# A change to a kernel

A Trainium2 kernel in raw Bass. Each change is traced through the code before it is run; then its result is given, and at the end why.

## The inputs

From the reference program:

~~~python
D_MODEL = 2048
BATCH = 1
SEQ = 256
DEPTH = 2
SB_WIDTH = D_MODEL // 2
SB_HEAD_DIM = 128
SB_HEADS = SB_WIDTH // SB_HEAD_DIM
QBLOCK = 128
RW_WIDTH = D_MODEL - SB_WIDTH
RW_HEAD_DIM = 64
RW_HEADS = RW_WIDTH // RW_HEAD_DIM
RW_DECAY_LORA = 64
RW_A_LORA = 64
RW_V_LORA = 32
RW_GATE_LORA = 160
RW_LNX_EPS = 64e-5
RW_KK_EPS = 1e-12
GDN_K_HEADS = 16
GDN_V_HEADS = 32
GDN_HEAD_DIM = 128
GDN_KEY_WIDTH = GDN_K_HEADS * GDN_HEAD_DIM
GDN_VAL_WIDTH = GDN_V_HEADS * GDN_HEAD_DIM
GDN_CONV_CH = 2 * GDN_KEY_WIDTH + GDN_VAL_WIDTH
GDN_CONV = 4
GDN_CHUNK = 64
GDN_NORM_EPS = 1e-6
GDN_QK_EPS = 1e-6
D_FF = 4 * D_MODEL
DN_ALPHA = (2 * DEPTH) ** 0.25
DN_BETA = (8 * DEPTH) ** -0.25
LN_EPS = 1e-5
N_EVEN = (DEPTH + 1) // 2
N_ODD = DEPTH // 2
EV_A_COLS = 3 * SB_WIDTH
EV_B_COLS = 3 * RW_WIDTH + RW_DECAY_LORA + RW_A_LORA + RW_GATE_LORA
EV_IN = EV_A_COLS + EV_B_COLS
OD_IN = GDN_CONV_CH + GDN_VAL_WIDTH + 2 * GDN_V_HEADS
~~~

The reference program's inputs, by name, type and shape:

~~~text
x: float32 [1, 256, 2048]
ev_w_in: float32 [1, 2048, 6432]
ev_shift: float32 [1, 3360]
ev_w0: float32 [1, 1024]
ev_w_up: float32 [1, 64, 1024]
ev_a0: float32 [1, 1024]
ev_a_up: float32 [1, 64, 1024]
ev_g_up: float32 [1, 160, 1024]
ev_k_k: float32 [1, 1024]
ev_k_a: float32 [1, 1024]
ev_r_k: float32 [1, 16, 64]
ev_lnx_g: float32 [1, 1024]
ev_lnx_b: float32 [1, 1024]
vres_w_down: float32 [0, 2048, 32]
vres_shift: float32 [0, 32]
vres_v0: float32 [0, 1024]
vres_v_up: float32 [0, 32, 1024]
ev_w_out: float32 [1, 2048, 2048]
od_w_in: float32 [1, 2048, 12352]
od_conv: float32 [1, 4, 8192]
od_a_log: float32 [1, 32]
od_dt_bias: float32 [1, 32]
od_norm_w: float32 [1, 128]
od_w_out: float32 [1, 4096, 2048]
ln1_g: float32 [2, 2048]
ln1_b: float32 [2, 2048]
mlp_w1: float32 [2, 2048, 8192]
mlp_w2: float32 [2, 8192, 2048]
ln2_g: float32 [2, 2048]
ln2_b: float32 [2, 2048]
~~~

## The kernel

This version passes the check below. Parts that the changes do not touch are left out, as marked.

~~~python
from contextlib import ExitStack
import concourse.bass as bass
from concourse import mybir
F32 = mybir.dt.float32
F32R = mybir.dt.float32r
ALU = mybir.AluOpType
ACT = mybir.ActivationFunctionType
P = 128
D = 2048
T = 256
KT = D // P
TT = T // P
UK = 2
UNITS = KT // UK
RING = 4
LAND = 4
WIDE = 512
NARROW = 384
GROUPS = 8
FF = 4 * D
FG = FF // D
# ... lines 22 to 28 left out
P_OUT0 = P_GROUPS0 + 2 * GROUPS
P_MLP0 = P_OUT0 + 4
P_L1 = P_MLP0 + 8 * FG
P_OUT1A = P_L1 + 3 * 5
P_L1B = P_OUT1A + 4
P_OUT1B = P_L1B + 3 * 3
P_MLP1 = P_OUT1B + 4
PANELS = P_MLP1 + 8 * FG
B_OUT0 = P_OUT0
B_MLP0 = B_OUT0 + 8
B_L1 = B_MLP0 + 8 * FG
B_OUT1A = B_L1 + 3 * 5
B_L1B = B_OUT1A + 4
B_OUT1B = B_L1B + 3 * 3
B_MLP1 = B_OUT1B + 8
HOPS0 = (3, 3, 1, 2, 2, 1) + 20 * (1,)
HOPS0Z = HOPS0[:-1] + (4,)
HOPS_LORA = 16 * (1,)
HOPS1S = (3, 3, 3, 3, 3, 2, 3) + 14 * (1,) + (3, 2, 3, 3, 3)
HOPS1W = HOPS1S[:21] + (3, 2, 2, 2, 3, 2)
HOPS_SOLO = 12 * (4,)
HOPS_GATES = 8 * (2,) + (5,) + 9 * (3,)
# ... lines 51 to 56 stand in the diff
C_SHARED = 608
C0_BIG, C0_TRI, C0_BO, C0_BO64, C0_RW, C0_RST = 0, 384, 512, 640, 768, 896
C0_N = 1152
C1_GM, C1_SL = 0, 256
C1_N = 384
WS = 53215 - 36864 - C_SHARED - 32 - 6 * KT + (UNITS - LAND) * UK * WIDE - 2048 - 192
class Steps:
    def __init__(self, eng, sem):
        self.eng, self.sem, self.total, self.n, self.base, self.per = eng, sem, 0, 0, 0, None
    def enter(self, i, per):
        self.base, self.per, self.n = i * per + self.total, per, 0
# ... lines 68 to 70 left out
    def settle(self):
        self.eng.wait_ge(self.sem, self.base + self.n)
# ... lines 73 to 75 left out
        self.base, self.n, self.per = self.total, 0, None
# ... lines 77 to 85 left out
def interleave(mixer, hops, units, one, ends, hook, ahead, begun=False, late=None, u0=0,
               wait=None):
    if not begun:
        for u in range(LEAD):
            one(u0 + u)
    wait = wait or (1 if mixer else 2)
    hops = hops if mixer else units * (1,)
    for y in range(len(hops) + wait + 1):
        if mixer and y < len(hops):
            next(mixer)
        for u in range(units):
            if hop_of(2 * u, 2 * units, hops) == y and (ahead or u + LEAD < units):
                one(u0 + u + LEAD)
        for j, e in enumerate(ends):
            after = y - hop_of(2 * e + 1, 2 * units, hops) - wait
            if after in (0, 1):
                hook(j, after)
    if mixer:
        assert next(mixer, "over") == "over"
    if late:
        late()
def then(*parts):
    for part in parts:
        yield from (None for _ in range(part)) if isinstance(part, int) else part
# ... lines 110 to 116 left out
def trunk(nc, stop, x, xt, w384, w512, wba, consts, c0, c1, prm0, lora, conv, rows1, normw, ln, lnt, out):
    ctx = ExitStack()
    with ctx:
# ... lines 120 to 122 left out
        def S(name):
            if name not in sems:
                sems[name] = ctx.enter_context(nc.semaphore(name))
            return sems[name]
# ... lines 127 to 129 left out
        xres = sb("xres", [P, TT, D])
        aT = sb("aT", [P, KT, 2, T], F32R)
        aTh, aTl = aT[:, :, 0, :], aT[:, :, 1, :]
        hTh = sb("hTh", [P, KT, T], F32R)
# ... lines 134 to 137 left out
        lnT = sb("lnT", [P, 3, 2, KT])
        UTf = sb("utf", [P, 2, TT, 4, P], F32R)
        SLr = sb("slr", [P, P + 64], F32R)
        ppf, mpf = (ctx.enter_context(nc.psum_tensor(name, [P, 4 * WIDE], F32)) for name in ("pp", "mp"))
        pp, mp = ([a[:, b * 2 * WIDE:(b + 1) * 2 * WIDE] for b in range(2)] for a in (ppf, mpf))
        mb = [mpf[:, b * WIDE:(b + 1) * WIDE] for b in range(4)]
        quad = (ppf, mpf)
        ring = (*pp, *mp)
# ... lines 146 to 151 left out
        eps_ln, eps_lnx, eps_kk, eps_l2, ln_qs, ln_decay = (small[:, j:j + 1] for j in range(6))
        xstage = xres[:, :, :].rearrange("p t d -> p (t d)")
        mv = small[:, 8:12].rearrange("p (t s) -> p t s", t=TT)
        rstd = small[:, 12:14]
# ... lines 156 to 158 left out
        stats = lay(TT * 4 * 6).rearrange("p (t c s) -> p t c s", t=TT, c=4)
        hid = lay(2 * WIDE)
        scaled_x = [r2(hid[:, i * WIDE:(i + 1) * WIDE], a=UK) for i in range(2)]
# ... lines 162 to 166 left out
        k0 = lay(C0_N)
# ... lines 168 to 241 left out
        gates = lay(7 * 64).rearrange("p (s c h) -> p s c h", s=7, c=TT)
# ... lines 243 to 261 left out
        def _(sp):
            sp.dma_start(xstage[:, 0:WIDE], xt[:, 0:WIDE]).then_inc(S("x_in0"), 16)
            def load(n, src, width):
                for q in range(UNITS):
                    sp.wait_ge(S("lo_ready"), n * UNITS + (q + 1 + UNITS - LAND))
                    sp.dma_start(raw[:, q % LAND, :, 0:width], src[:, q, :, :]).then_inc(S(f"landed{q % LAND}"), 16)
            with sp.Fori(0, P_OUT0) as i:
                load(i, w384[bass.ds(i * UNITS, UNITS)].rearrange("q p k c -> p q k c"), NARROW)
            with sp.Fori(0, 4 if stop == 1 else PANELS - P_OUT0) as i:
                load(i + P_OUT0, w512[bass.ds(i * UNITS, UNITS)].rearrange("q p k c -> p q k c"), WIDE)
# ... lines 272 to 278 stand in the diff
        def _(pool):
            def load_ln(k):
                pool.wait_ge(S("ws_free"), k + 1)
                pool.dma_start(lng, ln[2 * k:2 * k + 1, :].partition_broadcast(P)).then_inc(S("ln_in"), 16)
                pool.dma_start(lnb, ln[2 * k + 1:2 * k + 2, :].partition_broadcast(P)).then_inc(S("ln_in"), 16)
            pool.wait_ge(S("x_in1"), 16)
            for n in (3, 4):
                lo, hi = X_PIECES[n]
                pool.dma_start(xstage[:, lo * WIDE:hi * WIDE], xt[:, lo * WIDE:hi * WIDE]).then_inc(S(f"x_in{n}"), 16)
# ... lines 288 to 290 left out
            pool.dma_start(k0, c0).then_inc(S("masks_in"), 16)
            pool.dma_start(lnT[:, :, :, :], lnt.rearrange("p (k s c) -> p k s c", k=3, s=2)).then_inc(S("masks_in"), 16)
            pool.wait_ge(S("xlo"), 8)
            pool.dma_start(xres[:, :, :], x.rearrange("(t p) d -> p t d", p=P)).then_inc(S("residual_in"), 16)
# ... lines 295 to 308 left out
            load_ln(3)
        @block.tensor
        def _(pe):
# ... lines 312 to 318 stand in the diff
                if half != 1:
                    pe.wait_ge(S("lo_ready"), n * UNITS + (u + 1 + UNITS))
                if ready is not None and half != 1:
                    pe.wait_ge(S("hid_ready"), ready)
                slot = u % RING
                halves = (0, 1) if half is None else (half,)
                for j in range(TT if mode == "A" else width // P):
                    for kk in halves:
                        k = ks[kk]
                        c = slice(j * P, (j + 1) * P)
                        if mode == "E":
# ... lines 330 to 332 left out
                            last = mm(o[:, 0:T], wl[:, slot, kk, c], ah[:, k, :], start=False, stop=end and kk == 1,
                                      skip_group_check=True)
                            continue
                        if mode == "B":
# ... lines 337 to 339 left out
                            opens = first is not None and kk == 0 and j % 2 == 0
                        else:
                            o = ring[buf][:, j * WIDE:(j + 1) * WIDE]
                            pairs = [(ah[:, k, c], wh[:, slot, kk, :]), (ah[:, k, c], wl[:, slot, kk, :]),
                                     (al[:, k, c], wh[:, slot, kk, :])]
                            opens = first is not None and kk == 0
# ... lines 346 to 358 stand in the diff
                for t in range(TT):
                    c = slice(t * P, (t + 1) * P)
                    for u, buf, ks, first, opens, ends in units:
                        if t == 0:
                            if first is not None:
                                pe.wait_ge(S("evacuated"), first)
                            pe.wait_ge(S("lo_ready"), n * UNITS + (u + 1 + UNITS))
                        o = ring[buf][:, t * WIDE:(t + 1) * WIDE]
                        for kk, k in enumerate(ks):
                            slot = u % RING
                            for m, (lhs, rhs) in enumerate(((ah[:, k, c], wh[:, slot, kk, :]), (ah[:, k, c], wl[:, slot, kk, :]),
                                                            (al[:, k, c], wh[:, slot, kk, :]))):
                                last = mm(o, lhs, rhs, start=opens and kk == 0 and m == 0, stop=ends and kk == 1 and m == 2,
                                          skip_group_check=True)
                        if t:
                            last.then_inc(S("unit_used"), 1)
                        elif ends:
                            last.then_inc(S("tail"), 1)
            def drive(one, units, u0=0, mixer=None, hops=()):
                if mixer is None:
                    for u in range(units):
                        one(u0 + u)
                    return
                for y in range(len(hops)):
                    next(mixer)
                    for h in range(2 * units):
                        if hop_of(h, 2 * units, hops) == y:
                            one(u0 + h // 2, h % 2)
                assert next(mixer, "over") == "over"
            def late(one, u_late, name, seen):
                def held(u, half=None):
                    if u == u_late and half == 0:
                        pe.wait_ge(S(name), seen)
                    one(u, half)
                return held
            A, H = (aTh, aTl), (hTh, hTl)
            def first_x():
                for y in range(UNITS):
# ... lines 397 to 417 stand in the diff
            pe.sem_inc(S("lora_used"), 1)
            pe.sem_inc(S("rw_o"), 1)
            pe.sem_inc(S("hid_ready"), 1)
            drive(blocks(0, 0, "B", A, (1,), NARROW), UNITS, 0, first_x(), HOPS_X)
# ... lines 422 to 432 left out
            def mix0(m, ahead=True):
                m1 = m + 1
                yield
                pe.wait_ge(S("evacuated"), 2 * m + (2 + P_GROUPS0 + 2))
# ... lines 437 to 439 left out
                mm(mb[3][:, T:T + P], sbq[:, 1, P:T], sbq[:, 0, P:T], start=True, stop=True,
                   skip_group_check=True).then_inc(S("scores"), 1)
# ... lines 442 to 445 left out
                mm(mb[0][:, T:2 * T], lw[:, 2, :], loT[:, 2, :], start=False, stop=True,
                   skip_group_check=True).then_inc(S("lora_used"), 1)
# ... lines 448 to 455 left out
                mm(mb[3][:, P:T], vtk[:, 1, :], sba[:, T:384], start=False, stop=True,
                   skip_group_check=True).then_inc(S("sb_o"), 1)
# ... lines 458 to 533 left out
                for h in range(2):
                    for t, hf in QUADS:
                        last = mm(mb[2 + t][half(1 - hf), h * T:h * T + HC], XT0[half(t), h, 1 - hf, :],
                                  AVs[half(t), (2 * hf + h) * HC:(2 * hf + h + 1) * HC], start=h == 0, stop=True,
                                  skip_group_check=True)
# ... lines 539 to 545 left out
                for n in range(4):
                    t, hf = divmod(n, 2)
                    st_in, y_ = (Sb, Sa)[n % 2], mb[2][:, n * P:(n + 1) * P]
                    if n:
                        pe.wait_ge(S("state0"), 3 * m + n)
                        if n < 3:
                            last = mm(mb[0][:, 0:P], KR[:, hf, 0, :, :].rearrange("p t c -> p (t c)"), st_in, start=True, stop=True,
                                      skip_group_check=True)
# ... lines 554 to 561 left out
                    if n < 3:
                        mm(mb[3][:, 0:P], BK[:, n, :], UV[:, n, :], start=True, stop=True,
                           skip_group_check=True).then_inc(S("dS"), 1)
# ... lines 565 to 567 left out
                    mm(y_, UV[:, n, :], GM[:, n, :, 1, :], start=n == 0, stop=True,
                       skip_group_check=True).then_inc(S("y_psum"), 1)
# ... lines 570 to 572 left out
                mm(mb[1][:, 0:T], bo, rk, start=True, stop=True, skip_group_check=True).then_inc(S("ymean"), 1)
                yield
                pe.wait_ge(S("ysq"), m1)
                mm(mb[0][:, T:2 * T], bo64, ksq, start=True, stop=True, skip_group_check=True).then_inc(S("yvar"), 1)
                yield
            def group0(i):
                return blocks(i * 2 + P_GROUPS0, i * 2 + P_GROUPS0, "B", A, (0, 1), NARROW)
            pe.wait_ge(S("masks_in"), 48)
            drive(group0(0), 2 * UNITS, 0, first_gates(), HOPS_LORA)
            with pe.Fori(1, GROUPS - 1) as i:
# ... lines 583 to 610 stand in the diff
                pe.wait_ge(S("wba_split"), 1)
                for k in range(KT):
                    for t in range(TT):
                        for a, w in ((aTh, wbh), (aTh, wbl), (aTl, wbh)):
                            last = mm(mb[0][:, t * 64:(t + 1) * 64], a[:, k, t * P:(t + 1) * P], w[:, k, :],
                                      start=k == 0 and a is aTh and w is wbh and t == 0, stop=k == KT - 1 and a is aTl,
                                      skip_group_check=True)
                    if k == KT - 1:
                        last.then_inc(S("ba_out"), 1)
                    if k % 2:
                        yield
                pe.wait_ge(S("g_ready"), 1)
                gvf = gv.rearrange("p c h -> p (c h)")
                mm(mb[1][:, 0:64], UT, gvf, start=True, stop=True, skip_group_check=True)
                mm(mb[1][:, 64:128], ones, gvf, start=True, stop=True, skip_group_check=True).then_inc(S("gsum"), 1)
                yield
# ... lines 627 to 631 left out
            def mix1(g, whole=False):
# ... lines 633 to 714 left out
                def heads(bank, lhs, rhs, name):
                    for h in range(4):
                        last = mm(bank[:, h * P:(h + 1) * P], lhs[:, h, :], rhs[:, h, :], start=h == 0, stop=True,
                                  skip_group_check=True)
# ... lines 719 to 743 left out
                yield
                if whole:
                    transpose_o(g, 1, mb[3])
# ... lines 747 to 753 stand in the diff
            pe.wait_ge(S("mix1_out"), 7)
            drive(late(blocks(P_OUT1A, B_OUT1A, "A", H, (1, 0, 1, 0), WIDE), 6, "mix1_out", 8), 4 * UNITS, 0, mix1(4, True), HOPS1W)
            drive(group1(P_L1B, B_L1B, 1), 3 * UNITS, 0, then(12), HOPS_SOLO)
            drive(group1(P_L1B + 3, B_L1B + 3, 0), 3 * UNITS, 0, mix1(5, True), HOPS1W)
            drive(group1(P_L1B + 6, B_L1B + 6, 1), 3 * UNITS, 0, mix1(6, True), HOPS1W)
# ... lines 759 to 765 stand in the diff
            go = nc.scalar.activation
            st = Steps(act, S("act_steps"))
            def split(n, q, width):
                act.wait_ge(S(f"landed{q % LAND}"), n * (16 * UNITS // LAND) + 16 * (q // LAND + 1))
                act.wait_ge(S("unit_used"), n * UNITS + (q + 1))
                nc.scalar.copy(wh[:, q % RING, :, 0:width], raw[:, q % LAND, :, 0:width]).then_inc(S("hi_ready"), 1)
            def first_x():
                def high(y):
                    act.wait_ge(S(f"x_in{[n for n, (lo, hi) in enumerate(X_PIECES) if lo <= y < hi][0]}"), 16)
                    nc.scalar.copy(aTh[:, UK * y:UK * y + UK, :],
                                   r2(xstage[:, y * WIDE:(y + 1) * WIDE], a=UK)).then_inc(S("xhi"), 1)
# ... lines 777 to 779 left out
                yield
                for y in range(LEAD, UNITS):
                    high(y)
# ... lines 783 to 788 stand in the diff
                        act.wait_ge(S("xT"), 7 * (k - 1) + r + 1)
# ... lines 790 to 801 stand in the diff
                    high(r)
                    yield
                yield
# ... lines 805 to 816 stand in the diff
                    st.settle()
                    go(rstd[:, t:t + 1], rstd[:, t:t + 1], ACT.Exp, scale=-0.5).then_inc(S("ln_rstd"), 1)
            for n in (1, 2):
                lo, hi = X_PIECES[n]
                act.dma_start(xstage[:, lo * WIDE:hi * WIDE], xt[:, lo * WIDE:hi * WIDE]).then_inc(S(f"x_in{n}"), 16)
# ... lines 822 to 825 left out
            def lora_acts():
                used(0, UNITS - 1)
                act.wait_ge(S("zeroed"), 1)
                nc.scalar.copy(lobuf[:, :, 1:T + 1], r2(pp[1][:, 0:3 * T], a=3)).then_inc(S("evacuated"), 1)
# ... lines 830 to 833 left out
                go(loT[:, 1:3, :], loT[:, 1:3, :], ACT.Exp, scale=-1.0).then_inc(S("lo_exp"), 1)
# ... lines 835 to 849 left out
            def gates(m):
                act.wait_ge(S("gates_psum"), m + 1)
                st(go(ew[:, 0:T], mb[0][:, 0:T], ACT.Exp, scale=-1.0, bias=nprm[:, bass.ds(m, 1), 0]))
                go(ew[:, T:2 * T], mb[1][:, 0:T], ACT.Exp, scale=-1.0,
                   bias=nprm[:, bass.ds(m, 1), 1]).then_inc(S("gates_exp"), 1)
                yield
                act.wait_ge(S("gates_bounded"), m + 1)
                st(go(ew, ew, ACT.Ln, bias=1.0))
                st.settle()
                st(go(sigw, sigw, ACT.Exp, scale=-1.0, bias=ln_decay))
                go(av, av, ACT.Exp, scale=-1.0).then_inc(S("gates0"), 1)
                yield
                act.wait_ge(S("cum"), m + 1)
                st(go(pinc, cum, ACT.Exp, scale=-1.0))
                st(go(pinv, cum, ACT.Exp))
                go(pexc, pexc, ACT.Exp, scale=-1.0).then_inc(S("powers"), 1)
                yield
# ... lines 867 to 954 left out
            def group0(i, first=False, last=False):
# ... lines 956 to 961 left out
                def hook(j, after):
# ... lines 963 to 965 left out
                    if j == 0:
                        if not first:
                            act.wait_ge(S("shifted"), i * 2 - 1)
                        nc.scalar.copy(pb[:, :, 1:T + 1], r2(pp[0][:, 0:3 * T], a=3)).then_inc(S("evacuated"), 1)
                    else:
# ... lines 971 to 973 left out
                        nc.scalar.copy(sbq[:, 1:3, :], r2(pp[1][:, T:3 * T], a=2)).then_inc(S("evacuated"), 1)
                return 2 * UNITS, one, (7, 15), hook, True, True
            def wide(n):
                return lambda u: split(n + u // UNITS, u % UNITS, WIDE)
            def nothing(j, after):
                pass
            interleave(lora_acts(), HOPS_LORA, *group0(0, True))
            st.leave_straight()
            PER = 19
            with act.Fori(1, GROUPS - 1) as i:
                st.enter(i - 1, PER)
# ... lines 985 to 993 stand in the diff
            def mlp(n0, b0, k):
                def body(f, ahead, mixer=None):
                    n = f * 8 + n0
                    def hook(j, after):
                        if j >= 4:
                            return
                        seen = f * 4 + (4 * FG * k + j + 1)
                        if not after:
                            used(n, j * UNITS + UNITS - 1)
                            act.wait_ge(S("hid_ready"), seen)
                            nc.scalar.copy(r2(hid, a=4), r2(quad[j % 2][:, :], a=4)[:, :, T:2 * T]).then_inc(S("hid_act"), 1)
                        else:
                            act.wait_ge(S("hid_sq"), seen)
                            nc.scalar.copy(hTh[:, 4 * j:4 * j + 4, :], r2(hid, a=4)).then_inc(S("hid_act"), 1)
                    interleave(mixer, HOPS_MLP, 8 * UNITS, wide(n), [UNITS * j + UNITS - 1 for j in range(8)], hook, ahead,
                               begun=True, wait=2)
# ... lines 1010 to 1023 left out
            def gates():
# ... lines 1025 to 1186 left out
            def group1(n, par, before=None, late=False):
                def hook(j, after):
                    if after or j == 2:
                        return
                    used(n, j * UNITS + UNITS - 1)
                    if before is not None:
                        act.wait_ge(S("conv"), before * 2)
                    nc.scalar.copy(cbuf[:, 4 * j:4 * j + 4, 3:T + 3], r2(pp[(par + j) % 2][:, :], a=4)).then_inc(S("evacuated"), 1)
                return 3 * UNITS, wide(n), (7, 15, 23), hook, True, True, None if late else z_out(n, par)
            def z_out(n, par):
                def copy():
                    used(n, 3 * UNITS - 1)
                    nc.scalar.copy(zs, r2(pp[par][:, :], a=TT)).then_inc(S("evacuated"), 1)
# ... lines 1200 to 1216 left out
            interleave(mix1(7, 3, whole=True, more=False), HOPS1W, 24, wide(P_OUT1B), (), nothing,
                       True, begun=True)
# ... lines 1219 to 1224 left out
        def _(dve):
            tt, ts, stt = nc.vector.tensor_tensor, nc.vector.tensor_scalar, nc.vector.scalar_tensor_tensor
            st = Steps(dve, S("dve_steps"))
            def f(ap):
                return ap.bitcast(F32)
            def rep(ap, n):
                return ap.unsqueeze(1).to_broadcast([P, n, ap.shape[-1]])
            def split(n, q, width):
                dve.wait_ge(S("hi_ready"), n * UNITS + (q + 1))
                tt(wl[:, q % RING, :, 0:width], raw[:, q % LAND, :, 0:width], f(wh[:, q % RING, :, 0:width]),
                   ALU.subtract).then_inc(S("lo_ready"), 1)
            def first_x():
                def low(y):
                    dve.wait_ge(S("xhi"), y + 1)
                    ks = slice(UK * y, UK * y + UK)
                    tt(aTl[:, ks, :], r2(xstage[:, y * WIDE:(y + 1) * WIDE], a=UK), f(aTh[:, ks, :]),
                       ALU.subtract).then_inc(S("xlo"), 1)
                for q in range(LEAD):
                    low(q)
                    split(0, q, NARROW)
                yield
                for y in range(LEAD, UNITS):
                    low(y)
# ... lines 1248 to 1264 stand in the diff
            def residual(k, per):
                for r in range(8):
                    c, t = divmod(r, TT)
                    cols = slice(c * WIDE, (c + 1) * WIDE)
                    o = xres[:, t, cols]
                    if r == 0:
                        dve.wait_ge(S("x_transposed"), k)
                    st(tt(o, o, lng[:, cols], ALU.mult))
                    st.settle()
                    tt(o, o, lnb[:, cols], ALU.add).then_inc(S("x_ready"), 1)
# ... lines 1275 to 1281 stand in the diff
            def add_residual(b, j, buf, scale, stat):
                dve.wait_ge(S("evacuated"), b + 2)
                o = xres[:, :, j * WIDE:(j + 1) * WIDE]
                if scale:
                    stt(o, o, ALPHA, r2(ring[buf], a=TT), ALU.mult, ALU.add).then_inc(S("evacuated"), 1)
                else:
                    tt(o, o, r2(ring[buf], a=TT), ALU.add).then_inc(S("evacuated"), 1)
                if stat:
                    dve.wait_ge(S("evacuated"), b + 3)
                    for t in range(TT):
                        st(nc.vector.bn_stats(stats[:, t, j, :], xres[:, t, j * WIDE:(j + 1) * WIDE]))
            def sigmoid_tail(ap):
                st(ts(ap, ap, 1e30, 1.0, ALU.min, ALU.add))
                st.settle()
# ... lines 1296 to 1313 stand in the diff
                        used(n, u)
                        tt(o, o, add, ALU.add).then_inc(S("evacuated"), 1)
                        dve.wait_ge(S("evacuated"), b + 3)
# ... lines 1317 to 1326 stand in the diff
                o = xres[:, t, cols]
                st(stt(o, o, mv[:, t, 0:1], lng[:, cols], ALU.subtract, ALU.mult))
                st.settle()
                if c == 0:
                    dve.wait_ge(S("ln_rstd"), TT * k + t + 1)
                stt(o, o, rstd[:, t:t + 1], lnb[:, cols], ALU.mult, ALU.add).then_inc(S("x_ready"), 1)
# ... lines 1333 to 1388 left out
            def gates(m):
                dve.wait_ge(S("gates_exp"), m + 1)
                ts(ew, ew, 1e18, None, ALU.min).then_inc(S("gates_bounded"), 1)
                yield
                dve.wait_ge(S("gates0"), m + 1)
                st(nc.vector.tensor_tensor_scan(cum, rst, sigw, 0.0, ALU.mult, ALU.add))
                st.settle()
                tt(pexc, cum, sigw, ALU.subtract).then_inc(S("cum"), 1)
                yield
            dve.wait_ge(S("masks_in"), 48)
            def mix0(m, ahead=True):
# ... lines 1400 to 1530 left out
                tt(hTl[:, bass.ds(m * 2 + 1, 1), :], yn.unsqueeze(1), f(hTh[:, bass.ds(m * 2 + 1, 1), :]),
                   ALU.subtract).then_inc(S("mix0_out"), 1)
                dve.wait_ge(S("mix0_out"), m1)
                yield
            def nothing(j, after):
                pass
            def narrow(n, last=False):
                def one(u):
                    if last and u >= 2 * UNITS:
                        split(P_OUT0, u - 2 * UNITS, WIDE)
                    else:
                        split(n + u // UNITS, u % UNITS, NARROW)
# ... lines 1543 to 1551 stand in the diff
            interleave(lora_acts(), HOPS_LORA, 2 * UNITS, narrow(P_GROUPS0), (), nothing, True, True)
            st.leave_straight()
            PER = 40
            with dve.Fori(1, GROUPS - 1) as i:
                st.enter(i - 1, PER)
                interleave(mix0(i - 1), HOPS0, 2 * UNITS, narrow(i * 2 + P_GROUPS0), (), nothing, True, True)
# ... lines 1558 to 1569 stand in the diff
                    ln_tile(0, r)
                return
            def mlp(n0, b0, k):
                def body(f_, ahead, last, mixer=None):
                    n = f_ * 8 + n0
                    def hook(j, after):
                        seen = f_ * 4 + (4 * FG * k + j + 1)
                        if j < 4 and not after:
                            dve.wait_ge(S("hid_act"), seen * 2 - 1)
                            tt(r2(hid, a=4), r2(hid, a=4), r2(quad[j % 2][:, :], a=4)[:, :, 0:T],
                               ALU.add).then_inc(S("evacuated"), 1)
                            dve.wait_ge(S("evacuated"), f_ * 8 + (b0 + j + 3))
                            stt(hid, hid, 0.0, hid, ALU.max, ALU.mult).then_inc(S("hid_sq"), 1)
                        elif j < 4:
                            dve.wait_ge(S("hid_act"), seen * 2)
# ... lines 1585 to 1590 stand in the diff
                               begun=True, wait=2)
                body(0, True, False, then(new_x(2 * k + 1), 6, residual(2 * k + 1, 1), 42))
                with dve.Fori(1, FG - 1) as f_:
                    body(f_, True, False)
# ... lines 1595 to 1616 left out
            def gates():
# ... lines 1618 to 1810 left out
            def group1(n):
                return 3 * UNITS, wide(n), (), nothing, True, True
# ... lines 1813 to 1823 left out
            interleave(solo(), HOPS_SOLO, *group1(P_L1B), wait=1)
            interleave(mix1(5, B_L1B, 1, whole=True), HOPS1W, *group1(P_L1B + 3))
            interleave(mix1(6, B_L1B + 3, 2, whole=True), HOPS1W, *group1(P_L1B + 6))
# ... lines 1827 to 1836 stand in the diff
    s, t = a[:, None], a[None, :]
    cc = np.zeros((P, C_SHARED), np.float32)
    cc[:, C_ID:C_ID + P] = s == t
    cc[:, C_ONES:C_ONES + P] = 1
    s64, t64 = s % HC, t[:, 0:HC]
    for lv in range(1, 6):
        w = 1 << lv
        cols = np.arange(HC).reshape(-1, 2, w)[:, 0, :].reshape(-1)[None, :]
# ... lines 1845 to 1865 left out
def layout(x, ev_w_in, ev_shift, ev_w0, ev_w_up, ev_a0, ev_a_up, ev_g_up, ev_k_k, ev_k_a, ev_r_k, ev_lnx_g, ev_lnx_b,
# ... lines 1867 to 1871 left out
    def unit(w, rows):
        return np.stack([w[r:r + P] for r in rows], axis=1)
# ... lines 1874 to 1884 left out
    def put(w, first=0, last=UNITS, rows=lambda q: (2 * P * q, 2 * P * q + P)):
# ... lines 1886 to 1895 left out
    def put_group(g):
        w = od_w_in[0]
# ... lines 1898 to 1904 stand in the diff
    for g in range(5):
        put_group(g)
    for j in range(4):
        put(od_w_out[0][0:D, j * WIDE:(j + 1) * WIDE])
    for g in range(5, GROUPS):
        put_group(g)
    for first, last in ((0, 6), (6, 8)):
# ... lines 1912 to 1922 left out
    lo = np.zeros(384, np.float32)
# ... lines 1924 to 1960 left out
~~~

## The check

Each version is built for the chip and then run in the instruction-level simulator with its race detector on. The run must end, and the outputs must be finite and agree with the reference within bounds. A version can fail by a data race, a semaphore race, a deadlock, NaN or inf, wrong values, a read of memory that it has not written, or a refusal by the build. The simulator fills memory that was never written with NaN and refuses most reads of bytes that still belong to an earlier tile.

## Change 1, to the kernel above

~~~diff
--- before.py
+++ after.py
@@ -51,6 +51,8 @@
 HOPS_X = 8 * (1,)
 X_PIECES = ((0, 1), (1, 2), (2, 4), (4, 6), (6, 8))
 HOPS_MLP = 64 * (1,)
+HOPS_E = 2 * (1,) + 31 * (2,)
+HOPS_G = 2 * (1,) + HOPS_GATES[1:]
 HC = 64
 QUADS = ((0, 0), (1, 1), (0, 1), (1, 0))
 C_ID, C_ONES, C_LV, C_M0, C_I64, C_M0T = 0, 128, 256, 416, 480, 544
@@ -272,7 +274,7 @@
             o = out.rearrange("(t p) d -> p t d", p=P)
             for r in range(8):
                 t, c = divmod(r, 4) if stop != 1 else divmod(r, TT)[::-1]
-                sp.wait_ge(S("x_ready"), (0 if stop == 1 else 48) + r + 1)
+                sp.wait_ge(S("x_ready"), (0 if stop == 1 else 54) + r + 1)
                 sp.dma_start(o[:, t, c * WIDE:(c + 1) * WIDE], xres[:, t, c * WIDE:(c + 1) * WIDE]).then_inc(S("stored"), 16)
             sp.wait_ge(S("stored"), 16 * 8)
         @block.gpsimd
@@ -312,7 +314,7 @@
             mm = nc.tensor.matmul
             def to_tiles():
                 pe.sem_inc(S("tiles"), 1)
-            def unit(n, u, mode, act, buf, width, ks, first=None, end=False, half=None, ready=None):
+            def unit(n, u, mode, act, buf, width, ks, first=None, end=False, half=None, ready=None, ends=False):
                 ah, al = act
                 if first is not None and half != 1:
                     pe.wait_ge(S("evacuated"), first)
@@ -346,13 +348,16 @@
                         for m, (lhs, rhs) in enumerate(pairs):
                             last = mm(o, lhs, rhs, start=opens and m == 0, stop=end and kk == 1 and m == 2,
                                       skip_group_check=True)
+                    if ends and j == 0:
+                        last.then_inc(S("tail"), 1)
                 if half != 0:
                     last.then_inc(S("unit_used"), 1)
-            def blocks(n, b, mode, act, bufs, width, per=UNITS, u0=0, k0=0, lag=2):
+            def blocks(n, b, mode, act, bufs, width, per=UNITS, u0=0, k0=0, lag=2, ends=None):
                 def one(u, half=None):
                     j, q = divmod(u - u0, per)
                     unit(n, u, mode[j % len(mode)], act, bufs[j], width, (k0 + 2 * q, k0 + 2 * q + 1),
-                         first=b + (j + 3 - (lag if j == 0 else 2)) if q == 0 else None, end=q == per - 1, half=half)
+                         first=b + (j + 3 - (lag if j == 0 else 2)) if q == 0 else None, end=q == per - 1, half=half,
+                         ends=u == ends)
                 return one
             def tail(n, act, units):
                 ah, al = act
@@ -397,21 +402,32 @@
                     pe.wait_ge(S("xlo"), y + 1)
                     yield
             def new_x(k):
+                def keep_clock(count):
+                    if k == 2:
+                        pe.wait_ge(S("evacuated"), B_L1 + 1)
+                    for _ in range(count):
+                        mm(pp[0][:, 0:T] if k == 2 else mb[3][:, 0:T], hTh[:, 0, 0:P], hTh[:, 0, :], start=True, stop=True,
+                           skip_group_check=True)
                 def turn(r):
-                    pe.wait_ge(S("x_ready"), 16 * (k - 1) + 2 * (r // 2) + 2)
                     if r >= 4:
-                        pe.wait_ge(S("xhi"), 8 * k + r - 3)
-                    for e in range(UK):
-                        for t in range(TT):
+                        pe.wait_ge(S("xhi"), 9 * k + r - 3)
+                    for t in range(TT):
+                        if r >= 2 or t == 0:
+                            pe.wait_ge(S("x_ready"), 18 * (k - 1) + (4 + 2 * (r // 2) if r >= 2 else r + 1))
+                        else:
+                            pe.wait_ge(S("x_ready"), 18 * (k - 1) + r + 3)
+                        for e in range(UK):
                             last = nc.tensor.transpose(mb[r % 4][:, e * T + t * P:e * T + (t + 1) * P],
                                                        xres[:, t, (UK * r + e) * P:(UK * r + e + 1) * P], ident)
                     last.then_inc(S("xT" if r < 7 else "x_transposed"), 1)
-                for r in range(3):
-                    turn(r)
-                for y in range(UNITS):
-                    if 0 < y <= 5:
-                        turn(y + 2)
-                    pe.wait_ge(S("xlo"), 8 * k + y + 1)
+                keep_clock(16)
+                turn(0)
+                turn(1)
+                keep_clock(6)
+                for y in range(UNITS + 1):
+                    if 0 < y <= 6:
+                        turn(y + 1)
+                    pe.wait_ge(S("xlo"), 9 * k + y)
                     yield
             pe.sem_inc(S("unit_used"), RING)
             pe.sem_inc(S("evacuated"), 2)
@@ -583,28 +599,28 @@
                 drive(group0(i), 2 * UNITS, 0, mix0(i - 1), HOPS0)
             drive(group0(GROUPS - 1), 2 * UNITS, 0, mix0(GROUPS - 2), HOPS0)
             pe.wait_ge(S("mix0_out"), GROUPS - 2)
-            drive(late(blocks(P_OUT0, B_OUT0, "A", H, (0, 1, 0, 1), WIDE, per=7), 6, "mix0_out", GROUPS - 1), 28, 0,
-                  mix0(GROUPS - 1, False), HOPS0Z)
+            drive(blocks(P_OUT0, B_OUT0, "A", H, (0, 1, 0, 1), WIDE, per=6), 24, 0, mix0(GROUPS - 1, False), HOPS0Z)
             pe.wait_ge(S("mix0_out"), GROUPS)
-            drive(blocks(P_OUT0, B_OUT0 + 4, "A", H, (0, 1, 0, 1), WIDE, per=1, u0=28, k0=14), 4, 28)
+            drive(blocks(P_OUT0, B_OUT0 + 4, "A", H, (0, 1, 0, 1), WIDE, per=2, u0=24, k0=12, ends=31), 8, 24)
             if stop == 1:
                 return
             def mlp(n0, b0, k):
-                def body(f, mixer=None, late=0):
+                def body(f, mixer=None, late=0, over=False):
                     n, b = f * 8 + n0, f * 8 + b0
-                    drive(blocks(n, b, "E", A, (0, 1, 0, 1), WIDE), 4 * UNITS, 0, mixer, HOPS_MLP[:32])
+                    drive(blocks(n, b, "E", A, (0, 1, 0, 1), WIDE), 4 * UNITS, 0, mixer, HOPS_E)
                     for u in range(4 * UNITS - late):
                         j, q = divmod(u, UNITS)
                         ready = f * 4 + (4 * FG * (k - 1) // 2 + (UK * q + 1) // 4 + 2) if j == 0 and q % 2 == 0 else None
                         unit(n, u + 4 * UNITS, "A", H, j, WIDE, (2 * q, 2 * q + 1),
-                             first=b + (4 + j + 1) if q == 0 else None, end=q == UNITS - 1, ready=ready)
+                             first=b + (4 + j + 1) if q == 0 else None, end=q == UNITS - 1, ready=ready,
+                             ends=over and u == 4 * UNITS - 1)
                     if late:
                         tail(n, H, [(8 * UNITS - late + q, 3, (KT - 2 * late + 2 * q, KT - 2 * late + 2 * q + 1), None, False,
                                      q == late - 1) for q in range(late)])
                 body(0, then(new_x(k), 24))
                 with pe.Fori(1, FG - 1) as f:
                     body(f)
-                body(FG - 1, late=0 if k == 1 else 4)
+                body(FG - 1, late=0 if k == 1 else 4, over=k == 1)
             mlp(P_MLP0, B_MLP0, 1)
             def gates():
                 yield
@@ -747,7 +763,7 @@
                     yield
             def group1(n, b, par):
                 return blocks(n, b, "BBA", A, (par, 1 - par, par), WIDE)
-            drive(group1(P_L1, B_L1, 0), 3 * UNITS, 0, then(new_x(2), gates()), HOPS_GATES)
+            drive(group1(P_L1, B_L1, 0), 3 * UNITS, 0, then(new_x(2), gates()), HOPS_G)
             drive(group1(P_L1 + 3, B_L1 + 3, 1), 3 * UNITS, 0, mix1(0, True), HOPS1W)
             for g in range(1, 4):
                 drive(group1(P_L1 + 3 * g + 3, B_L1 + 3 * g + 3, 1 - g % 2), 3 * UNITS, 0, mix1(g, True), HOPS1W)
@@ -759,7 +775,7 @@
             pe.wait_ge(S("mix1_out"), 13)
             drive(late(blocks(P_OUT1B, B_OUT1B, "A", H, (0, 1, 0, 1), WIDE, per=6), 4, "mix1_out", 14), 24, 0, mix1(7, True), HOPS1W)
             pe.wait_ge(S("mix1_out"), 16)
-            drive(blocks(P_OUT1B, B_OUT1B + 4, "A", H, (0, 1, 0, 1), WIDE, per=2, u0=24, k0=12), 8, 24)
+            drive(blocks(P_OUT1B, B_OUT1B + 4, "A", H, (0, 1, 0, 1), WIDE, per=2, u0=24, k0=12, ends=31), 8, 24)
             mlp(P_MLP1, B_MLP1, 3)
         @block.scalar
         def _(act):
@@ -783,6 +799,10 @@
                     yield
                 yield
             def new_x(k):
+                def part(r, e):
+                    c = UK * r + e
+                    return go(scaled_x[r % 2][:, e, :], mb[r % 4][:, e * T:(e + 1) * T], ACT.Identity,
+                              scale=lnT[:, k - 1, 0, c:c + 1], bias=lnT[:, k - 1, 1, c:c + 1])
                 def high(r):
                     y = scaled_x[r % 2]
                     if r < 7:
@@ -790,12 +810,18 @@
                     else:
                         act.wait_ge(S("x_transposed"), k)
                     if r >= 2:
-                        act.wait_ge(S("xlo"), 8 * k + r - 1)
-                    for e in range(UK):
-                        c = UK * r + e
-                        st(go(y[:, e, :], mb[r % 4][:, e * T:(e + 1) * T], ACT.Identity, scale=lnT[:, k - 1, 0, c:c + 1],
-                              bias=lnT[:, k - 1, 1, c:c + 1]))
+                        act.wait_ge(S("xlo"), 9 * k + r - 1)
+                    st(part(r, 0))
+                    if r >= 2:
+                        st(part(r, 1))
                     st.settle()
+                    if r == 0:
+                        nc.scalar.copy(aTh[:, 0, :], y[:, 0, :]).then_inc(S("xhi"), 1)
+                        act.wait_ge(S("x_odd"), 2 * (k - 1) + 1)
+                        nc.scalar.copy(aTh[:, 1, :], y[:, 1, :]).then_inc(S("xhi"), 1)
+                        return
+                    if r == 1:
+                        act.wait_ge(S("x_odd"), 2 * (k - 1) + 2)
                     nc.scalar.copy(aTh[:, UK * r:UK * r + UK, :], y).then_inc(S("xhi"), 1)
                 high(0)
                 for r in range(1, UNITS):
@@ -805,12 +831,6 @@
             def used(n, u):
                 act.wait_ge(S("unit_used"), n * UNITS + (u + 1 + RING))
             def layer_norm(k):
-                if k < 3:
-                    act.wait_ge(S("ln_var"), TT * k + TT)
-                    st(go(rstd, mv[:, :, 1], ACT.Ln, bias=eps_ln))
-                    st.settle()
-                    go(rstd, rstd, ACT.Exp, scale=-0.5).then_inc(S("ln_rstd"), TT)
-                    return
                 for t in range(TT):
                     act.wait_ge(S("ln_var"), TT * k + t + 1)
                     st(go(rstd[:, t:t + 1], mv[:, t, 1:2], ACT.Ln, bias=eps_ln))
@@ -985,9 +1005,9 @@
                 interleave(mix0(i - 1), HOPS0, *group0(i))
             st.leave(GROUPS - 2)
             interleave(mix0(GROUPS - 2), HOPS0, *group0(GROUPS - 1, last=True))
-            interleave(mix0(GROUPS - 1, False), HOPS0Z, 28, wide(P_OUT0), (), nothing, True, begun=True)
+            interleave(mix0(GROUPS - 1, False), HOPS0Z, 24, wide(P_OUT0), (), nothing, True, begun=True)
             st.leave_straight()
-            interleave(None, (), 4, wide(P_OUT0), (), nothing, stop != 1, begun=True, u0=28)
+            interleave(None, (), 8, wide(P_OUT0), (), nothing, stop != 1, begun=True, u0=24)
             layer_norm(0)
             if stop == 1:
                 return
@@ -1248,17 +1268,40 @@
                     yield
                 yield
             def new_x(k):
-                dve.wait_ge(S("ln_rstd"), TT * k)
-                for c in range(4):
-                    for t in range(TT):
-                        o = xres[:, t, c * WIDE:(c + 1) * WIDE]
-                        ts(o, o, mv[:, t, 0:1], rstd[:, t:t + 1], ALU.subtract, ALU.mult).then_inc(S("x_ready"), 1)
+                def norm(t, lo, hi):
+                    o = xres[:, t, lo * T:hi * T]
+                    ts(o, o, mv[:, t, 0:1], rstd[:, t:t + 1], ALU.subtract, ALU.mult).then_inc(S("x_ready"), 1)
+                def odd(r):
+                    dve.wait_ge(S("xT"), 7 * (k - 1) + r + 1)
+                    c = UK * r + 1
+                    ts(scaled_x[r][:, 1, :], mb[r][:, T:2 * T], lnT[:, k - 1, 0, c:c + 1], lnT[:, k - 1, 1, c:c + 1],
+                       ALU.mult, ALU.add).then_inc(S("x_odd"), 1)
+                    dve.wait_ge(S("x_odd"), 2 * (k - 1) + r + 1)
                 def low(r):
-                    dve.wait_ge(S("xhi"), 8 * k + r + 1)
+                    dve.wait_ge(S("xhi"), 9 * k + r + 1)
                     ks = slice(UK * r, UK * r + UK)
                     tt(aTl[:, ks, :], scaled_x[r % 2], f(aTh[:, ks, :]), ALU.subtract).then_inc(S("xlo"), 1)
-                low(0)
-                for r in range(1, UNITS):
+                def low_one(e):
+                    dve.wait_ge(S("xhi"), 9 * k + e)
+                    tt(aTl[:, e, :], scaled_x[0][:, e, :], f(aTh[:, e, :]), ALU.subtract).then_inc(S("xlo"), 1)
+                dve.wait_ge(S("ln_rstd"), TT * (k - 1) + 1)
+                norm(0, 0, 1)
+                norm(0, 1, 2)
+                dve.wait_ge(S("ln_rstd"), TT * k)
+                norm(1, 0, 1)
+                norm(1, 1, 2)
+                norm(0, 2, 4)
+                odd(0)
+                low_one(0)
+                norm(1, 2, 4)
+                low_one(1)
+                odd(1)
+                low(1)
+                yield
+                for r in range(2, UNITS):
+                    if r < 4:
+                        norm(0, 2 * r, 2 * r + 2)
+                        norm(1, 2 * r, 2 * r + 2)
                     low(r)
                     yield
                 yield
@@ -1275,7 +1318,7 @@
                     if r % per == per - 1:
                         yield
                 if k in (1, 3):
-                    dve.wait_ge(S("x_ready"), 16 * k)
+                    dve.wait_ge(S("x_ready"), 18 * k)
                     dve.sem_inc(S("ws_free"), 1)
             def used(n, u):
                 dve.wait_ge(S("unit_used"), n * UNITS + (u + 1 + RING))
@@ -1296,18 +1339,15 @@
                 st(nc.vector.reciprocal(ap, ap))
                 st.settle()
             def layer_norm(k):
-                st.settle()
-                for t in range(TT):
-                    nc.vector.bn_aggr(mv[:, t, :], stats[:, t, :, :].rearrange("p c s -> p (c s)")).then_inc(S("ln_var"), 1)
                 dve.wait_ge(S("ln_in"), 32 * (k + 1))
                 dve.wait_ge(S("ln_var"), TT * (k + 1))
-            def tail(n, b, u):
+            def last_panel(n, b, u, buf, k, after=lambda t: None):
                 dve.wait_ge(S("evacuated"), b + 2)
                 cols = slice(3 * WIDE, 4 * WIDE)
                 for t in range(TT):
-                    o, add = xres[:, t, cols], ring[3][:, t * WIDE:(t + 1) * WIDE]
+                    o, add = xres[:, t, cols], ring[buf][:, t * WIDE:(t + 1) * WIDE]
                     if t == 0:
-                        dve.wait_ge(S("tail"), 1)
+                        dve.wait_ge(S("tail"), k + 1)
                         st(tt(o, o, add, ALU.add))
                         st.settle()
                     else:
@@ -1317,10 +1357,12 @@
                     st(nc.vector.bn_stats(stats[:, t, 3, :], o))
                     st.settle()
                     nc.vector.bn_aggr(mv[:, t, :], stats[:, t, :, :].rearrange("p c s -> p (c s)")).then_inc(S("ln_var"), 1)
-                    dve.wait_ge(S("ln_in"), 32 * 4)
-                    dve.wait_ge(S("ln_var"), TT * 3 + t + 1)
-                    for c in range(4):
-                        ln_tile(3, TT * c + t)
+                    after(t)
+            def final(t):
+                dve.wait_ge(S("ln_in"), 32 * 4)
+                dve.wait_ge(S("ln_var"), TT * 3 + t + 1)
+                for c in range(4):
+                    ln_tile(3, TT * c + t)
             def ln_tile(k, r):
                 c, t = divmod(r, TT)
                 cols = slice(c * WIDE, (c + 1) * WIDE)
@@ -1543,9 +1585,12 @@
                 return one
             def wide(n):
                 return lambda u: split(n + u // UNITS, u % UNITS, WIDE)
-            def out_hook(n, b, bufs, per, u0, scale, stat):
+            def out_hook(n, b, bufs, per, u0, scale, stat, norm=None):
                 def hook(j, after):
                     if not after:
+                        if j == 3 and norm is not None:
+                            last_panel(n, b + 3, u0 + 4 * per - 1, bufs[3], norm)
+                            return
                         used(n, u0 + per * j + per - 1)
                         add_residual(b + j, j, bufs[j], scale, stat)
                 return [per * j + per - 1 for j in range(4)], hook
@@ -1558,12 +1603,12 @@
             st.leave(GROUPS - 2)
             interleave(mix0(GROUPS - 2), HOPS0, 2 * UNITS, narrow(2 * GROUPS - 1, True), (), nothing, True, True)
             dve.wait_ge(S("residual_in"), 16)
-            interleave(mix0(GROUPS - 1, False), HOPS0Z, 28, wide(P_OUT0), *out_hook(P_OUT0, B_OUT0, (0, 1, 0, 1), 7, 0, True, False), True,
+            interleave(mix0(GROUPS - 1, False), HOPS0Z, 24, wide(P_OUT0), *out_hook(P_OUT0, B_OUT0, (0, 1, 0, 1), 6, 0, True, False), True,
                        begun=True)
             dve.sem_inc(S("ws_free"), 1)
             st.leave_straight()
-            interleave(None, (), 4, wide(P_OUT0), *out_hook(P_OUT0, B_OUT0 + 4, (0, 1, 0, 1), 1, 28, False, True), stop != 1,
-                       begun=True, u0=28)
+            interleave(None, (), 8, wide(P_OUT0), *out_hook(P_OUT0, B_OUT0 + 4, (0, 1, 0, 1), 2, 24, False, True, 0), stop != 1,
+                       begun=True, u0=24, wait=1)
             layer_norm(0)
             if stop == 1:
                 for r in range(8):
@@ -1585,6 +1630,9 @@
                             tt(hTl[:, 4 * j:4 * j + 4, :], r2(hid, a=4), f(hTh[:, 4 * j:4 * j + 4, :]),
                                ALU.subtract).then_inc(S("hid_ready"), 1)
                         elif j >= 4 and not after:
+                            if last and j == 7:
+                                last_panel(n, f_ * 8 + (b0 + 7), 8 * UNITS - 1, 3, 1)
+                                return
                             used(n, j * UNITS + UNITS - 1)
                             add_residual(f_ * 8 + (b0 + j), j - 4, j - 4, mixer is not None, last)
                     interleave(mixer, HOPS_MLP, 8 * UNITS, wide(n), [UNITS * j + UNITS - 1 for j in range(8 if ahead else 7)], hook, ahead,
@@ -1827,10 +1875,11 @@
             interleave(mix1(7, B_L1B + 6, 3, whole=True, more=False), HOPS1W, 24, wide(P_OUT1B),
                        *out_hook(P_OUT1B, B_OUT1B, (0, 1, 0, 1), 6, 0, False, False), True, begun=True)
             dve.sem_inc(S("ws_free"), 1)
-            interleave(None, (), 8, wide(P_OUT1B), *out_hook(P_OUT1B, B_OUT1B + 4, (0, 1, 0, 1), 2, 24, False, True), True, begun=True, u0=24)
+            interleave(None, (), 8, wide(P_OUT1B), *out_hook(P_OUT1B, B_OUT1B + 4, (0, 1, 0, 1), 2, 24, False, True, 2), True, begun=True, u0=24,
+                       wait=1)
             layer_norm(2)
             mlp(P_MLP1, B_MLP1, 1)
-            tail((FG - 1) * 8 + P_MLP1, (FG - 1) * 8 + (B_MLP1 + 7), 8 * UNITS - 1)
+            last_panel((FG - 1) * 8 + P_MLP1, (FG - 1) * 8 + (B_MLP1 + 7), 8 * UNITS - 1, 3, 3, final)
 def constants():
     import numpy as np
     a = np.arange(P)
@@ -1898,7 +1947,7 @@
         put(np.concatenate([w[:, 256 * g:256 * g + 256], w[:, 2048 + 256 * g:2048 + 256 * g + 256]], axis=1))
         put(w[:, 4096 + 512 * g:4096 + 512 * g + 512])
         put(w[:, 8192 + 512 * g:8192 + 512 * g + 512])
-    for first, last in ((0, 7), (7, 8)):
+    for first, last in ((0, 6), (6, 8)):
         for j in range(4):
             put(ev_w_out[0][:, j * WIDE:(j + 1) * WIDE], first, last, lambda q: (P * q, 1024 + P * q))
     put_mlp(0)
~~~

### Trace

1. Hunks in order.
- `HOPS_E`, `HOPS_G`: new pacing tuples.
- SP: the final store base on `x_ready` goes 48 to 54.
- PE: `unit`/`blocks` gain `ends`, which increments `tail`. `new_x` gains `keep_clock` (writes pp[0] or mb[3], reads hTh), 9 trips and new `x_ready`/`xhi`/`xlo` numbers. Out0 is cut 24+8 instead of 28+4. mlp gains `over`. The gates drive uses `HOPS_G`. Out1B gets `ends=31`.
- ACT: `new_x` splits r=0 and waits on new `x_odd`. `layer_norm` works per t for all k. Unit counts become 24/8.
- DVE: `new_x` is rewritten with `norm`, `odd`, `low_one`. `layer_norm` loses its settle and aggregation. `tail` becomes `last_panel`, called for k=0..3.
- Layout: pieces (0,6),(6,8).

2. Does `HOPS_E` fit? Its sum is 2+62=64 and its length 33. `new_x` on PE now yields UNITS+1=9 times, and 9+24=33. `HOPS_G` is 1+1+14+5+27=48, length 19 against the old 18, with one extra yield. Hop 0 takes half 0, hop 1 takes half 1, and hop y>=2 takes what old hop y-1 took, so the gates part meets the same units as before. DVE `new_x` yields after `low(1)`, six times for r=2..7, and once more: 8, so 8+6+8+42=64 holds. `hop_of` itself is left out.

3. `xhi` and `xlo`. `first_x` leaves each at 8. Each `new_x` adds 9, so the base is 9k-1.
- `low_one(e)` waits xhi 9k+e: first copy 9k, second 9k+1.
- `low(r)` waits 9k+r+1, reached by copy r.
- PE y=0 waits xlo 9k (`low_one(0)`), y=1 waits 9k+1, y=2 waits 9k+2 (`low(1)`), y=8 waits 9k+8 (`low(7)`).
- PE `turn(4)` waits xhi 9k+1, both copies of r=0. `turn(7)` waits 9k+4, copy 3. The ACT copies follow the x_odd waits, so mb[0] and mb[1] have also been read by DVE.
- ACT r=2 waits xlo 9k+1, both low parts of scaled_x[0]; r=7 waits 9k+6, `low(5)`.

4. `x_ready`: six norms before the first yield, four more at r=2,3, then 8 residual tiles: 18 per layer. `turn(0)` waits +1 (norm(0,0,1)) and +3 (norm(1,0,1)). `turn(1)` waits +2 and +4. `turn(2)` and `turn(3)` wait +6, `turn(4)`/`turn(5)` +8, `turn(6)`/`turn(7)` +10. Three layers give 54, SP's new base, and `residual` waits 18*k. Columns lo*T to hi*T with T=256 equal UK*P per r.

5. Can the three engines stall on each other? DVE `odd(0)` needs turn(0), which needs +3, already issued. `low_one(0)` needs ACT's first copy, which needs only xT. ACT's second copy needs x_odd +1, issued earlier. `odd(1)` needs turn(1), which needs +4. PE y=1 `turn(2)` needs +6, met by norm(1,2,4) before `low_one(1)`. Even if a split at hop y needs unit y complete, unit 0 ends at PE hop 1 on xlo 9k+1, and unit 5 at hop 6 on `low(5)`, DVE hop 4. No cycle appears.

6. Out0. Group m fills hT indices 2m and 2m+1. Six units per panel read k=0..11, groups 0..5, after `mix0_out` >= 6, so removing `late` is sound. The other two per panel start at k0=12 after `mix0_out` >= 8. Layout pieces (0,6),(6,8) match 4*6+4*2=32 units. Unit 30 (j=3, q=0) waits evacuated B_OUT0+8, given by block B_OUT0+5, whose hook runs at local hop 4. Closed.

7. `tail`: out0 unit 31, mlp0 `over` unit, out1B unit 31, and the old `tail` give 1,2,3,4. `last_panel` waits k+1 for k=0..3. The increment sits on the last j=0 matmul and `unit_used` on the last j=1, so no instruction carries both. At t=0 DVE reads columns 0:512 of the ring buffer while PE writes 512:1024. The ring buffer is 2*WIDE, two banks, so these are different banks. The t=1 read waits `used`; `evacuated` rises once per block, as before.

8. Statistics. The removed `st.settle()` is replaced by the settle after `bn_stats(stats[:, t, 3, :], o)`, ahead of `bn_aggr`; chunks 0..2 were issued earlier through `st`. `ln_var` gains 2 per layer, ACT's per-t `ln_rstd` gains 2, and DVE waits TT*(k-1)+1, then TT*k. rstd column 0 is not rewritten while column 1 is computed.

9. `keep_clock`. For k=2 the wait on B_L1+1 says block B_L1-2 is evacuated, so ring 0 is free; the final panel in ring[3] (mb[2], mb[3]) is untouched. The first group unit reopens pp[0] with start. For k=1 and 3, out uses rings 0 and 1, and mb[3] was last used by the mixers, whose outputs PE awaited through `mix0_out` 8 or `mix1_out` 16. Some mixer readers are left out. hTh was complete before those units, and later hTh writers depend on later PE work.

10. Operands. `odd` is a tensor_scalar with one PSUM input, two fp32 [P,1] scalars from SBUF and an SBUF output: legal. hid columns written by DVE are free, since xT descends from x_ready and, through ln_rstd, from ACT. The wait on `x_odd` orders DVE's own later read.

11. Do `part(r, 0)` and `odd(r)` meet in one bank? For r=0,1 both start on the same xT value. ACT reads `mb[r][:, 0:T]` and DVE reads `mb[r][:, T:2 * T]`; mb[r] is 512 fp32, one bank. No wait orders the two reads. The Trainium skill's PSUM page says ScalarE-read with VectorE-read on one bank and quadrant collides on the chip, disjoint columns included. So on silicon this is a real hazard. As data accesses, both are reads of disjoint columns, with no writer beside them: PE `turn(4)` and `turn(5)` wait for both readers. Whether the check counts two reads of a bank as a conflict is not shown. Values in the simulator would be unaffected.

12. Weighing. Every count, bank reuse and layout order traced above agrees. The riskiest new access is DVE's `odd` beside ACT's `part` in mb[0] and mb[1]. Its data is protected by `x_odd` before the copies and by `xhi` before reuse, but the pair of reads stays unordered. If the detector treats read against read as a bank conflict, the failure is B. Otherwise nothing found stops the run. The forecast is a pass, with that reservation.

Verdict before the run: it passes the check (chance of passing: 62 in 100).

### Result

The version failed with a data race.

~~~text
PsumBankConflict: PSUM bank conflict (core 0): Activation READ(mp) and the earlier DVE READ(mp) both use PSUM bank 4, partitions 0-31, and nothing orders them: the earlier instruction is DVE instruction #827 and engine Activation is only synchronized with DVE instructions through #824.
Prior Instruction I-21524 : DVE TensorScalarPtr wait:S[xT]>=1 out=[dt.float32@ws_set+4400:[[17471, 128], [1, 256]]] in=[dt.float32@mp_set+256:[[2048, 128], [1, 256]], dt.float32@lnT_set+1:[[96, 128], [1, 1]], dt.float32@lnT_set+17:[[96, 128], [1, 1]]] op0=AluOpType.mult reverse0=False op1=AluOpType.add reverse1=False apply_transpose=False is_tensor_scalar_addr=False is_scalar_tensor_tensor=False is_tensor_tensor_scan=False negate_second_output=False  update:S[x_odd]++1
Current Instruction I-16899 : ACT Activation wait:S[xT]>=1 out=[dt.float32@ws_set+4144:[[17471, 128], [1, 256]]] in=[dt.float32@mp_set:[[2048, 128], [1, 256]], dt.float32@lnT_set+16:[[96, 128], [1, 1]], dt.float32@lnT_set:[[96, 128], [1, 1]], 0] func=ActivationFunctionType.Identity  update:S[act_steps]++1
~~~

## Trying a fix

Step 11 found it: I-21524 is `odd(0)`, DVE #827, and I-16899 is `part(0, 0)` for k=1; bank 4 is mb[0]. Activation knows DVE only through #824. Mb[1] has the same slip at r=1. Moving the `x_odd` waits before `part(r, 0)` orders both pairs.

~~~diff
--- before.py
+++ after.py
@@ -812,4 +812,6 @@
                     if r >= 2:
                         act.wait_ge(S("xlo"), 9 * k + r - 1)
+                    else:
+                        act.wait_ge(S("x_odd"), 2 * (k - 1) + r + 1)
                     st(part(r, 0))
                     if r >= 2:
@@ -818,9 +820,6 @@
                     if r == 0:
                         nc.scalar.copy(aTh[:, 0, :], y[:, 0, :]).then_inc(S("xhi"), 1)
-                        act.wait_ge(S("x_odd"), 2 * (k - 1) + 1)
                         nc.scalar.copy(aTh[:, 1, :], y[:, 1, :]).then_inc(S("xhi"), 1)
                         return
-                    if r == 1:
-                        act.wait_ge(S("x_odd"), 2 * (k - 1) + 2)
                     nc.scalar.copy(aTh[:, UK * r:UK * r + UK, :], y).then_inc(S("xhi"), 1)
                 high(0)
~~~

`x_odd` rises when `odd(r)` completes, so the Activation read of mb[0] or mb[1] now follows the DVE read. No cycle appears: `odd(0)` precedes every wait of `new_x` on `xhi`, and `odd(1)` needs only the r=0 copies, which do not wait for it. No count changes. The remaining risk is a later fault that this one hid, such as `keep_clock` in mb[3] against a left-out mixer reader, or an ordering in `last_panel`. Chance of passing: 80 in 100.

The patched version passed the check.

The pass confirms that the pairs in mb[0] and mb[1] are now ordered and that the check finds no later fault; the patched version was not run on a chip. The patch cures the fault. It gives up the overlap of `part(r, 0)` with `odd(r)`, though DVE keeps the odd halves. "`odd(1)` needs only the r=0 copies" is false: it also waits for `turn(1)` through `xT`. There is still no cycle, since the norms that `turn(1)` waits for are issued before `odd(0)`. For r=0, with ACT's `x_odd` wait left before its second copy as in change 1, placing `odd(0)` after `low_one(0)` would give the reverse order; with the patch's wait it would deadlock.

## Why change 1 failed

The rule comes from the message and from the Trainium skill's PSUM page: two engines on one bank and quadrant must be ordered, reads against reads included, disjoint columns too. Before the change ACT alone read both halves of each `mb[r % 4]` in `new_x`, so its queue kept the two reads apart. A chip would be harmed when the reads overlap: the page measures `PSUM_COLLISION` and wrong data for colliding readers (this kernel not run there).

The trace in hindsight. Step 11 found the exact pair and rightly said that no wait orders it. It left open "Whether the check counts two reads of a bank as a conflict". The check lists a data race among its failures, and the run reported this unordered pair of reads as one. The error is step 12's: it forecast a pass on that doubt, although the hazard on silicon had already been granted.

Step 10 called the operand legal and closed on columns and order by semaphore, without asking which other engine was in that bank. Step 5 saw that `odd(0)` needs `turn(0)` and that ACT's first copy needs only `xT`, and asked only about a cycle. Both steps hold for what they asked; step 11 then asked about the bank.

Step 7 did apply the bank test, separating DVE's columns from PE's by bank. Its ground for closing the `tail` read stands. The recounts of `xhi`, `xlo`, `x_ready` and the hop sums also stand, and the patched version passed with them unchanged. Step 3's "The ACT copies follow the x_odd waits" is false of the first r=0 copy, which comes before the wait; `turn(4)` waits for the second copy too, so its conclusion holds.

To carry over. When a change puts two engines on one PSUM tile, as here where ScalarE and VectorE each evacuate a half, work out the bank and the quadrants of each access; if they share a bank and a quadrant, they need an order, even if both are reads and touch disjoint columns.
